# A change to a kernel

A Trainium2 kernel in Tile. Each change is traced through the code before it is run; then its result is given, and at the end why.

## The inputs

From the reference program:

~~~python
D_MODEL = 1024
BATCH = 1
SEQ = 1024
DEPTH = 1
GRID_W = 64
D_MIX = 2 * D_MODEL
SSM_HEADS = 16
SSM_HEAD_DIM = 64
D_SSM = SSM_HEADS * SSM_HEAD_DIM
SSM_GROUPS = 2
HEADS_PER_GROUP = SSM_HEADS // SSM_GROUPS
D_STATE = 128
D_CONV = 5
CHUNK = 128
CONV_DIM = D_SSM + 2 * SSM_GROUPS * D_STATE
NA_HEADS = 16
NA_HEAD_DIM = 64
D_NA = NA_HEADS * NA_HEAD_DIM
NA_MAX_ROWS = 8
NA_COLS = 16
D_FF = 4 * D_MODEL
PROJ_DIM = D_SSM + CONV_DIM + 2 * SSM_HEADS + 3 * D_NA
EPS = 1e-5
kernel_name = "hymba_ssd_natten_sqrelu_block"
_drawn_inputs = setup_inputs
def setup_inputs(seed: int = 0) -> dict:
    key = jax.random.key(seed)
    ks = jax.random.split(key, 20)
    f32 = jnp.float32
    L = DEPTH
    nrm = lambda k, shape, s: jax.random.normal(k, shape, f32) * s
    dt0 = jnp.exp(jax.random.uniform(ks[4], (L, 2, SSM_HEADS), f32, np.log(1e-3), np.log(1e-1)))
    dt_bias = dt0 + jnp.log(-jnp.expm1(-dt0))
    a_log = jnp.log(jax.random.uniform(ks[5], (L, 2, SSM_HEADS), f32, 1.0, 16.0))
    return {
        "x": jax.random.normal(ks[0], (BATCH, SEQ, D_MODEL), f32),
        "norm_mix_w": 1.0 + nrm(ks[1], (L, D_MODEL), 0.02),
        "w_in": nrm(ks[2], (L, D_MODEL, PROJ_DIM), D_MODEL ** -0.5),
        "conv_w": nrm(ks[3], (L, D_CONV, CONV_DIM), D_CONV ** -0.5),
        "conv_b": nrm(ks[6], (L, CONV_DIM), 0.02),
        "dt_bias_fwd": dt_bias[:, 0],
        "dt_bias_bwd": dt_bias[:, 1],
        "a_log_fwd": a_log[:, 0],
        "a_log_bwd": a_log[:, 1],
        "d_skip": 1.0 + nrm(ks[7], (L, SSM_HEADS), 0.02),
        "ssm_norm_w": 1.0 + nrm(ks[8], (L, D_SSM), 0.02),
        "q_norm_w": 1.0 + nrm(ks[9], (L, NA_HEAD_DIM), 0.02),
        "k_norm_w": 1.0 + nrm(ks[10], (L, NA_HEAD_DIM), 0.02),
        "rel_pos_bias": nrm(ks[11], (L, NA_HEADS, 2 * NA_MAX_ROWS - 1, 2 * NA_COLS - 1), 0.1),
        "w_out": nrm(ks[12], (L, D_MIX, D_MODEL), D_MIX ** -0.5),
        "norm_mlp_w": 1.0 + nrm(ks[13], (L, D_MODEL), 0.02),
        "w_mlp_in": nrm(ks[14], (L, D_MODEL, D_FF), D_MODEL ** -0.5),
        "w_mlp_out": nrm(ks[15], (L, D_FF, D_MODEL), D_FF ** -0.5),
    }
def setup_inputs(seed=0):
    import zlib
    import numpy as np
    out = dict(_drawn_inputs(seed))
    spreads = {}
    factors = {'norm_mix_w': 2.885,
     'conv_b': 2.881,
     'd_skip': 8.0,
     'ssm_norm_w': 5.012,
     'q_norm_w': 8.0,
     'k_norm_w': 8.0,
     'rel_pos_bias': 6.867,
     'norm_mlp_w': 3.349}
    for name, (base, spread) in spreads.items():
        noise = np.random.default_rng([zlib.crc32(name.encode()), seed]).standard_normal(out[name].shape)
        drawn = base * np.exp(spread * noise) if base else spread * noise
        out[name] = __import__('jax').numpy.asarray(drawn.astype(out[name].dtype))
    for name, factor in factors.items():
        out[name] = (out[name] * factor).astype(out[name].dtype)
    return out
~~~

## The kernel

This version passes the check below. Parts that the changes do not touch are left out, as marked.

~~~python
from contextlib import ExitStack
from functools import partial
import numpy as np
import concourse.bass as bass
import concourse.tile as tile
from concourse import mybir
from concourse._compat import with_exitstack
F32 = mybir.dt.float32
F32R = mybir.dt.float32r
BF16 = mybir.dt.bfloat16
I32 = mybir.dt.int32
AF = mybir.ActivationFunctionType
# ... lines 13 to 15 left out
P = 128
T = 1024
D = 1024
NT = T // P
KD = D // P
PROJ = 5664
OFF_Z, OFF_X, OFF_DT, OFF_Q, OFF_K, OFF_V = 0, 1024, 2560, 2592, 3616, 4640
# ... lines 23 to 25 left out
HD = 64
def shape_constants():
    i = np.arange(P)
    ident = np.eye(P, dtype=np.float32)
# ... lines 30 to 33 left out
    lmask = (i[None, :] < i[:, None]).astype(np.int32)
    qi, qj = i // 8, i % 8
    r0 = np.clip(qi - 4, 0, 8)
# ... lines 37 to 46 left out
    return cst, lmask, np.concatenate(parts, axis=1)
# ... lines 48 to 73 left out
):
    nc = tc.nc
    mul, add, sub = ALU.mult, ALU.add, ALU.subtract
    cp = ctx.enter_context(tc.tile_pool(name="cp", bufs=1))
    wp = ctx.enter_context(tc.tile_pool(name="wp", bufs=1))
    ps = ctx.enter_context(tc.tile_pool(name="ps", bufs=1, space=PSUM))
    dr = ctx.enter_context(tc.tile_pool(name="dr", bufs=1, space=DRAM))
    phase = {}
    def enter_phase(ph, i, mm, extra):
        phase["ps"] = ph.enter_context(
            tc.tile_pool(name=f"ps{i}", bufs=1, space=PSUM, reuse_waits="tile")
# ... lines 85 to 94 left out
    def ps_mm(name="mm"):
        return phase["ps"].tile([P, 512], F32, tag="mm", name=name, bufs=phase["mm"])
    def ps_tp(name="tp"):
        return ps.tile([P, 512], F32, tag="tp", name=name, bufs=2)
    def ps_s(name="s"):
        return ps.tile([P, 512], F32, tag="s", name=name, bufs=2)
    def ps_v(name="v"):
        return phase["ps"].tile([P, 512], F32, tag="v", name=name, bufs=phase["v"])
    q_dr = dr.tile([8, 4, HD, T], F32, name="q_dr")
    k_dr = dr.tile([2, 2, 4, P, T], F32, name="k_dr")
    v_dr = dr.tile([NT, P, 16, 2, HD], F32, name="v_dr")
    sz_dr = dr.tile([NT, P, D], F32, name="sz_dr")
    xs_dr = dr.tile([NT, P, D], F32, name="xs_dr")
    seg_dr = dr.tile([2, NT, P, 2, 512], F32, name="seg_dr")
    sb_dr = dr.tile([2, NT, P, 512], F32, name="sb_dr")
# ... lines 110 to 112 left out
    cum_dr = dr.tile([2, P, P], F32, name="cum_dr")
    t2_dr = dr.tile([16, 16, 8, 384], F32, name="t2_dr")
    t1_dr = dr.tile([16, 8, 31, 24], F32, name="t1_dr")
    ident = cp.tile([P, P], F32, name="ident")
    half = cp.tile([P, 8], F32, name="half")
    nc.gpsimd.memset(half, -0.5)
    def load_w(view, lo_eng, n=1024):
# ... lines 120 to 123 left out
        raw = rpool.tile(
# ... lines 125 to 137 left out
    def load_w_nat(src, r0, nk, c0, lo_eng):
        tiles = []
        for k2 in range(nk // 2):
            v = src[r0 + 256 * k2 : r0 + 256 * (k2 + 1), c0 : c0 + 512]
            tiles.append(load_w(v.rearrange("(a p) f -> p a f", p=P), lo_eng))
        def get(k):
            hi, lo = tiles[k // 2]
            s = slice((k % 2) * 512, (k % 2) * 512 + 512)
            return hi[:, s], lo[:, s]
        return get
    def load_w_col(src, c0, n, lo_eng):
        v = src[:, c0 : c0 + n]
        hi, lo = load_w(v.rearrange("(k p) f -> p k f", p=P), lo_eng, KD * n)
        def get(k):
            s = slice(k * n, (k + 1) * n)
            return hi[:, s], lo[:, s]
        return get
    def mm3(pt, ah, al, bh, bl, first, last):
        nc.tensor.matmul(pt, lhsT=ah, rhs=bh, start=first, stop=False)
        nc.tensor.matmul(pt, lhsT=ah, rhs=bl, start=False, stop=False)
        return nc.tensor.matmul(pt, lhsT=al, rhs=bh, start=False, stop=last)
    def split_to(hl, src, eng):
        nc.scalar.activation(hl[0], src, AF.Copy)
        eng.tensor_tensor(hl[1], src, hl[0].bitcast(F32), op=sub)
    def split_from_psum(hi, lo, src, scalar=None):
        if scalar is None:
            top = nc.scalar.activation(hi, src, AF.Copy)
            nc.vector.tensor_tensor(lo, src, hi.bitcast(F32), op=sub)
        else:
            top = nc.scalar.activation(hi, src, AF.Copy, scale=scalar)
            nc.vector.scalar_tensor_tensor(
                lo, src, scalar, hi.bitcast(F32), op0=mul, op1=sub
            )
        return top
# ... lines 172 to 176 left out
    def inv_rms(pool, ss, n, width, tag):
        r = pool.tile([P, width], F32, tag=tag, name=tag, bufs=2)
        nc.gpsimd.tensor_scalar(r, ss, 1.0 / n, EPS, op0=mul, op1=add)
        nc.gpsimd.tensor_tensor(r, r, half[:, 0:width], op=ALU.pow)
        return r
    with ExitStack() as ph:
        enter_phase(ph, 1, 3, 1)
        hp = ph.enter_context(tc.tile_pool(name="hp", bufs=1))
        hTh = hp.tile([P, KD, T], F32R, name="hTh")
        hTl = hp.tile([P, KD, T], F32R, name="hTl")
        sp = ph.enter_context(tc.tile_pool(name="sp", bufs=1, side="right"))
        bT = sp.tile([P, 2, T], F32, name="bT")
        cT = sp.tile([P, 2, T], F32, name="cT")
        bNh = sp.tile([P, NT, 2, P], F32R, name="bNh")
        bNl = sp.tile([P, NT, 2, P], F32R, name="bNl")
        acum = sp.tile([P, 2, NT, 16], F32, name="acum")
        c1 = sp.tile([P, 2, NT, 16], F32, name="c1")
        e1 = sp.tile([P, 2, NT, 16], F32, name="e1")
        ed = sp.tile([P, 2, NT, 16], F32, name="ed")
        wd = sp.tile([P, 2, NT, 16], F32, name="wd")
        dt = sp.tile([P, 2, NT, 16], F32, name="dt")
        rcol = cp.tile([P, NT], F32, name="rcol")
        p1 = ExitStack()
        rp = p1.enter_context(tc.tile_pool(name="rp", bufs=1, side="right", reuse_waits="tile"))
        rrow = rp.tile([P, T], F32, name="rrow")
        with ExitStack() as p0:
            xp = p0.enter_context(tc.tile_pool(name="xp", bufs=8, side="right", reuse_waits="tile"))
            ssq = rp.tile([P, NT], F32, name="ssq")
            nrow = xp.tile([KD, P], F32, name="nrow", bufs=1)
            ncol = rp.tile([P, KD], F32, name="ncol")
            xb = x[0].rearrange("(i b j) d -> i b j d", b=8, j=8)
            xts = [xp.tile([P, D], F32, tag="xt", name="xt") for _ in range(NT)]
            early = {}
            def early_w(*fts):
                for ft in fts:
                    early[ft] = load_w_col(w_in[0], OFF_X + ft * P, P, nc.gpsimd)
            nc.sync.dma_start(ident, cst_d[:, 0:P])
            nc.sync.dma_start(nrow, norm_mix_w[0].rearrange("(k p) -> k p", p=P))
            for h in range(2):
                ts = range(4 * h, 4 * h + 4)
                for g in range(2):
                    s = slice(g * 512, (g + 1) * 512)
# ... lines 219 to 222 left out
                if h == 0:
# ... lines 224 to 226 left out
                    pn = ps_tp("pn")
                    nc.tensor.transpose(pn[:, 0:KD], nrow, ident[0:KD, 0:KD])
                    nc.vector.tensor_copy(ncol, pn[:, 0:KD])
                    early_w(9, 10, 11)
                for k in range(KD):
                    pt = (ps_tp, ps_s)[k % 2]("ptn")
                    for j, t in enumerate(ts):
                        nc.tensor.transpose(
                            pt[:, j * P : (j + 1) * P], xts[t][:, k * P : (k + 1) * P], ident
                        )
                    d = (slice(None), k, slice(h * 512, (h + 1) * 512))
                    top = split_from_psum(hTh[d], hTl[d], pt, ncol[:, k : k + 1])
                with tc.issue_after(top.ins):
                    for t in ts:
                        nc.scalar.activation(
                            xts[t], xts[t], AF.Square, accum_out=ssq[:, t : t + 1]
                        )
                s = slice(4 * h, 4 * h + 4)
                nc.gpsimd.tensor_scalar(rcol[:, s], ssq[:, s], 1.0 / D, EPS, op0=mul, op1=add)
                nc.gpsimd.tensor_tensor(rcol[:, s], rcol[:, s], half[:, s], op=ALU.pow)
                dg = rp.tile([P, 4, P], F32, tag="zs", name="dg", bufs=2)
                nc.vector.tensor_tensor(
                    dg,
                    ident.unsqueeze(1).broadcast_to([P, 4, P]),
                    rcol[:, s].unsqueeze(2).broadcast_to([P, 4, P]),
                    op=mul,
# ... lines 253 to 257 left out
        nc.sync.dma_start(prow[0:60, :], conv_w[0].rearrange("k (t p) -> (k t) p", p=P))
        nc.sync.dma_start(prow[60:72, :], conv_b[0].rearrange("(t p) -> t p", p=P))
        nc.sync.dma_start(prow[72:80, :], ssm_norm_w[0].rearrange("(t p) -> t p", p=P))
        for j in range(2):
            nc.sync.dma_start(prow[80:81, j * HD : (j + 1) * HD], q_norm_w)
            nc.sync.dma_start(prow[81:82, j * HD : (j + 1) * HD], k_norm_w)
        pp = ps_tp("pp")
        nc.tensor.transpose(pp[:, 0:82], prow, ident[0:82, 0:82])
        pcol = cp.tile([P, 82], F32, name="pcol")
        nc.vector.tensor_copy(pcol, pp[:, 0:82])
        nc.vector.tensor_scalar(
            pcol[:, 80:81], pcol[:, 80:81], HD**-0.5, None, op0=mul
        )
        lmask = sp.tile([P, P], I32, name="lmask")
        nc.sync.dma_start(lmask, lmask_d)
        dsk = sp.tile([P, 16], F32, name="dsk")
        nc.sync.dma_start(dsk, d_skip.partition_broadcast(P)[:, 0, :])
        def hb(v):
# ... lines 276 to 315 stand in the diff
                    wraw, w_in[0, :, OFF_DT : OFF_DT + 32].rearrange("(k p) f -> p k f", p=P)
                )
                wdt = qp.tile([P, KD, 2, 32], F32R, tag="xn", name="wdt")
                nc.scalar.activation(wdt[:, :, 0], wraw, AF.Copy)
                nc.gpsimd.tensor_tensor(
                    wdt[:, :, 1], wraw, wdt[:, :, 0].bitcast(F32), op=sub
                )
                dtT = qp.tile([P, T], F32, tag="acc", name="dtT")
                for h in range(2):
                    pt = ps_mm("pdt")
                    s = slice(h * 512, (h + 1) * 512)
                    for k in range(KD):
                        for i, ht in enumerate((hTh, hTl)):
                            nc.tensor.matmul(
                                pt[0:64],
                                lhsT=wdt[:, k].rearrange("p a f -> p (a f)"),
                                rhs=ht[:, k, s],
                                start=k + i == 0,
                                stop=k + i == KD,
# ... lines 335 to 337 left out
                    nc.vector.tensor_tensor(g, g, from_blocks(pt[32:64, :]), op=add)
                    nc.vector.tensor_tensor(g, g, from_blocks(rrow[0:32, s]), op=mul)
                ptd = ps_tp("ptd")
                for t in range(NT):
                    nc.tensor.transpose(
                        ptd[:, t * 32 : (t + 1) * 32],
                        dtT[0:32, t * P : (t + 1) * P],
                        ident[0:32, 0:32],
                    )
                bias = qp.tile([P, 2, 16], F32, name="bias", bufs=1)
                nega = qp.tile([P, 2, 16], F32, name="nega", bufs=1)
                nc.sync.dma_start(bias[:, 0, :], dt_bias_fwd.partition_broadcast(P)[:, 0, :])
                nc.sync.dma_start(bias[:, 1, :], dt_bias_bwd.partition_broadcast(P)[:, 0, :])
                nc.sync.dma_start(nega[:, 0, :], a_log_fwd.partition_broadcast(P)[:, 0, :])
                nc.sync.dma_start(nega[:, 1, :], a_log_bwd.partition_broadcast(P)[:, 0, :])
                sm = [P, 2, NT, 16]
                def tmp(name):
                    return qp.tile(sm, F32, tag="sm" + name, name=name, bufs=1)
                def bc(a):
                    return a.unsqueeze(2).broadcast_to(sm)
                xr = tmp("xr")
                nc.vector.tensor_tensor(
# ... lines 360 to 362 left out
                    op=add,
                )
                na = tmp("na")
                nc.vector.scalar_tensor_tensor(na, xr, -1.0, xr, op0=mul, op1=ALU.min)
# ... lines 367 to 369 left out
                nc.vector.tensor_scalar(nega, nega, -1.0, None, op0=mul)
                tt = tmp("tt")
                nc.vector.tensor_scalar(tt, u, 2.0, None, op0=add)
                nc.vector.reciprocal(tt, tt)
                nc.vector.tensor_tensor(tt, tt, u, op=mul)
                t2 = tmp("t2")
                nc.vector.tensor_tensor(t2, tt, tt, op=mul)
                pl = tmp("pl")
                nc.vector.tensor_scalar(pl, t2, 1.0 / 17, None, op0=mul)
                for n in (15, 13, 11, 9, 7, 5, 3):
                    nc.vector.scalar_tensor_tensor(pl, pl, 1.0 / n, t2, op0=add, op1=mul)
                nc.vector.scalar_tensor_tensor(pl, pl, 1.0, tt, op0=add, op1=mul)
                nc.vector.tensor_scalar(xr, xr, 0.0, None, op0=ALU.max)
                nc.vector.scalar_tensor_tensor(dt, pl, 2.0, xr, op0=mul, op1=add)
                la = tmp("la")
                nc.vector.tensor_tensor(la, dt, bc(nega), op=mul)
# ... lines 386 to 391 left out
                nc.scalar.activation(ed, pcv[:, 1], AF.Exp)
                nc.vector.tensor_tensor(wd, pcv[:, 1], acum, op=sub)
                nc.scalar.activation(wd, wd, AF.Exp)
                nc.vector.tensor_tensor(wd, wd, dt, op=mul)
                nc.scalar.activation(e1, acum, AF.Exp)
                nc.vector.tensor_scalar(c1, dt, 1e-37, None, op0=ALU.max)
                nc.scalar.activation(c1, c1, AF.Ln)
                nc.vector.tensor_tensor(c1, acum, c1, op=sub)
                ptc = ps_tp("ptc")
                for d in range(2):
                    nc.tensor.transpose(ptc[:, d * P : (d + 1) * P], acum[:, d], ident)
                cum = qp.tile([P, 256], F32, name="cum", bufs=1)
                nc.vector.tensor_copy(cum, ptc[:, 0:256])
                for d in range(2):
                    nc.sync.dma_start(cum_dr[d], cum[:, d * P : (d + 1) * P])
            def xbc(fts):
                todo = []
                for ft in fts:
                    eng = nc.gpsimd if ft > 7 else nc.vector
                    get = early.get(ft) or load_w_col(w_in[0], OFF_X + ft * P, P, eng)
                    ub = qp.tile([P, T + 4], F32, tag="ub", name="ub", bufs=4)
                    nc.gpsimd.memset(ub[:, 0:2], 0.0)
                    nc.gpsimd.memset(ub[:, T + 2 : T + 4], 0.0)
                    todo.append((ft, get, ub))
                for h in range(2):
                    for ft, get, ub in todo:
                        pt = ps_mm("px")
                        proj_col(get, P, h, pt)
                        nc.vector.tensor_tensor(
# ... lines 421 to 423 left out
                            op=mul,
                        )
                for ft, get, ub in todo:
                    conv(ft, ub)
            def conv(ft, ub):
                def tap(k):
                    return pcol[:, k * 12 + ft : k * 12 + ft + 1]
                acc = qp.tile([P, T], F32, tag="acc", name="acc")
                nc.scalar.activation(
# ... lines 433 to 435 left out
                    bias=pcol[:, 60 + ft : 61 + ft],
                    scale=tap(0),
                )
                for k in range(1, 5):
                    nc.vector.scalar_tensor_tensor(
                        acc, ub[:, k : k + T], tap(k), acc, op0=mul, op1=add
                    )
                dst = acc if ft < 8 else (bT, cT)[(ft - 8) // 2][:, ft % 2, :]
                nc.scalar.activation(dst, acc, AF.Silu)
                if ft >= 10:
                    return
                xn = qp.tile([P, NT, P], F32, tag="xn", name="xn") if ft < 8 else None
                for g in range(2):
                    pt = ps_tp("ptx")
                    for j in range(4):
                        c = 4 * g + j
                        nc.tensor.transpose(
                            pt[:, j * P : (j + 1) * P],
                            dst[:, c * P : (c + 1) * P],
                            ident,
                        )
                    pv = pt.rearrange("p (j f) -> p j f", j=4)
                    if ft < 8:
                        nc.scalar.copy(xn[:, 4 * g : 4 * g + 4, :], pv)
                    else:
                        s = (slice(None), slice(4 * g, 4 * g + 4), ft - 8)
                        split_from_psum(bNh[s], bNl[s], pv)
                if ft < 8:
                    nc.sync.dma_start(
                        xs_dr[:, :, ft * P : (ft + 1) * P].rearrange("c p f -> p c f"),
                        xn,
                    )
            xbc((8, 9, 10, 11))
# ... lines 469 to 506 stand in the diff
                    pt = ps_mm("pz")
                    for k in range(KD):
# ... lines 509 to 523 stand in the diff
            nc.gpsimd.memset(zt, 0.0)
            for r0 in (0, 23):
                nc.sync.dma_start(
                    t1_dr[:, :, r0 : r0 + 8, :].rearrange("h j r c -> (h j) (r c)"), zt
                )
            for j in range(8):
                nc.sync.dma_start(t1_dr[:, j, 8:23, :], rel_pos_bias[0, :, :, 7 - j : 31 - j])
            for i in range(16):
                nc.sync.dma_start(
                    t2_dr[:, i],
                    t1_dr[:, :, 15 - i : 31 - i, :].rearrange("h j r c -> h j (r c)"),
                )
            def gated(y1, c, g):
                gs = slice(g * 512, (g + 1) * 512)
                sz = qp.tile([P, 512], F32, tag="sz", name="sz")
                nc.sync.dma_start(sz, sz_dr[c, :, gs])
                nc.vector.tensor_tensor(y1, y1, sz, op=mul)
                ss = qp.tile([P, 1], F32, tag="ss", name="ss")
                nc.scalar.activation(sz, y1, AF.Square, accum_out=ss)
                r = inv_rms(qp, ss, 512, 1, "ry")
# ... lines 544 to 584 stand in the diff
                nc.vector.scalar_tensor_tensor(
                    jk, cb, 1.0, ident, op0=mul, op1=mul, accum_out=cd
                )
                cf = qp.tile([P, 8], F32, tag="cf", name="cf")
                nc.vector.scalar_tensor_tensor(
                    cf, dt[:, 1, c, hs], cd, dsk[:, hs], op0=mul, op1=add
                )
                y1 = qp.tile([P, 512], F32, tag="y1", name="y1")
                nc.gpsimd.tensor_tensor(h8(y1), h8(xs), hb(cf), op=mul)
                for gm in gms:
# ... lines 595 to 605 stand in the diff
                with tc.issue_after(mark):
                    mm3(pS, bNh[:, c, g, :], bNl[:, c, g, :], *xhl, True, True)
                if c == 0:
                    st[g] = qp.tile([P, 512], F32, tag="st", name="st", bufs=1)
                    nc.vector.tensor_copy(st[g], pS)
                else:
# ... lines 612 to 617 stand in the diff
            def finish(c, g, xs, gms, y1, mark):
                pd = ps_v("pd")
                with tc.issue_after(mark):
                    for e in range(8):
                        nc.tensor.matmul(
                            pd[:, e * HD : (e + 1) * HD],
                            lhsT=gms[e // 4][:, e % 4, :],
                            rhs=xs[:, e * HD : (e + 1) * HD],
                            start=True,
                            stop=True,
# ... lines 628 to 709 stand in the diff
        for a, b, f, l in ((ah, bh, first, False), (ah, bl, False, False), (al, bh, False, last)):
            nc.tensor.matmul(pt, lhsT=a, rhs=b, start=f, stop=l, skip_group_check=True)
    ring = {"raw": 0, "hl": 0}
    def ring_tile(key, pools, tags, dts):
        n = ring[key]
        ring[key] += 1
        pool = pools[n % len(pools)]
        return [
            pool.tile([P, 1024], d, tag=t, name=t, bufs=pools.count(pool))
            for t, d in zip(tags, dts)
        ]
    x2_dr = dr.tile([NT, P, D], F32, name="x2_dr")
    act_dr = [dr.tile([7, P, 4, 512], F32, name=f"act_dr{i}") for i in range(4)]
    x2s = ExitStack()
    x2p = x2s.enter_context(tc.tile_pool(name="x2p", bufs=1, reuse_waits="tile"))
    x2 = x2p.tile([P, NT, D], F32, name="x2")
    b0s = ExitStack()
    with ExitStack() as ph:
        enter_phase(ph, 2, 2, 0)
        b0 = b0s.enter_context(
            tc.tile_pool(name="b0", bufs=2, side="right", reuse_waits="tile")
        )
        pa = ExitStack()
        yp, cb, yt, b1, ap = (
            pa.enter_context(
                tc.tile_pool(name=n, bufs=2, side="right", reuse_waits="tile")
# ... lines 736 to 740 left out
        def split_na(yh, yl, y, eng):
            nc.scalar.activation(yh, y, AF.Copy)
            eng.tensor_tensor(yl, y, yh.bitcast(F32), op=sub)
        def w_out_part(part, yt):
            for f in range(4 * part + len(yt), 4 * part + 4):
# ... lines 746 to 748 left out
                if f < 8:
# ... lines 750 to 754 left out
                    for h in range(2):
                        pt = ps_tp("pty")
                        for j in range(4):
                            c = 4 * h + j
                            nc.tensor.transpose(
                                pt[:, j * P : (j + 1) * P], yf[:, c * P : (c + 1) * P], ident
                            )
                        pts.append(pt)
                    for h in range(2):
                        s = slice(h * 512, (h + 1) * 512)
                        split_from_psum(
                            yh[:, s], yl[:, s], pts[h], pcol[:, 72 + f : 73 + f]
# ... lines 767 to 770 left out
                yt.append((yh, yl))
            for h, t in ((h, t) for h in range(2) for t in range(NT)):
                if t == 0:
                    get = load_w_nat(w_out[0], 512 * part, 4, 512 * h, nc.gpsimd)
                pt = ps_mm("po")
                s = slice(t * P, (t + 1) * P)
                for k in range(4):
                    yh, yl = yt[k]
                    mm3(pt, yh[:, s], yl[:, s], *get(k), k == 0, k == 3)
# ... lines 780 to 784 left out
                nc.vector.tensor_tensor(d, d, pt, op=add)
                yield
        filler = []
        done = [0]
        def fill(n=1):
            while filler and n:
                try:
                    next(filler[0])
                    n -= 1
                except StopIteration:
                    filler.pop(0)
        kls = {}
        def load_qkv(p):
            bp = (b0, b1)[p % 2]
            q = bp.tile([P, 2, T], F32R, tag="q", name="q", bufs=1)
            nc.sync.dma_start(q.bitcast(F32), q_dr[p].rearrange("(h a) d t -> (a d) h t", h=2))
            k = bp.tile([P, 2, T], F32R, tag="k", name="k", bufs=1)
            for j in range(2):
                nc.sync.dma_start(
                    k[j * HD : (j + 1) * HD].bitcast(F32), k_dr[p // 4, 0, p % 4].rearrange("(h d) t -> d h t", h=2)
                )
            if p < 2:
                kls[p] = bp.tile([P, 2, T], F32R, tag="kl", name="kl", bufs=1)
                for j in range(2):
                    nc.gpsimd.memset(kls[p][HD * (1 - j) : HD * (2 - j), j].bitcast(F32), 0.0)
            kl = kls[p % 2]
            for j in range(2):
                hp = slice(HD * j, HD * j + HD)
                nc.sync.dma_start(kl[hp, j].bitcast(F32), k_dr[p // 4, 1, p % 4, hp])
# ... lines 814 to 819 left out
        def bias_for(h):
            raw = cb.tile([P, 384], F32, tag="braw", name="braw", bufs=1)
# ... lines 822 to 835 left out
        def attend(hh, mb, q, k, kl, v, yT, den, late):
            hp = slice(HD * hh, HD * hh + HD)
            nmx = ap.tile([P, 8], F32, tag="nmx", name="nmx")
            pv = [ps_v("pv0"), None]
            def weigh(g):
                b0, b1 = max(g - 1, 0), min(g + 2, NT)
                for i in range(2):
                    c0, c1 = max(b0, 4 * i), min(b1, 4 * i + 4)
                    if c0 >= c1:
                        continue
                    first, last = g == 3 * i, g == 4 + 3 * i
# ... lines 847 to 857 left out
                    if last:
                        yo = to_grid(yT[hp], i)
# ... lines 860 to 864 left out
            for b in range(NT):
# ... lines 866 to 874 left out
                mark = nc.tensor.matmul(
# ... lines 876 to 879 left out
                nc.vector.tensor_tensor_reduce(
# ... lines 881 to 883 left out
                    scale=-1.0,
# ... lines 885 to 889 left out
                nc.scalar.activation(
# ... lines 891 to 894 left out
                    scale=-1.0,
# ... lines 896 to 919 left out
        def divide(p, yT, den):
# ... lines 921 to 927 left out
            rb = ap.tile([P, T], F32, tag="rb", name="rb", bufs=1)
# ... lines 929 to 933 left out
            for h in range(2):
                yo = to_grid(yT, h)
# ... lines 936 to 946 left out
                    hl = b0.tile([P, 2, T], F32R, tag=tag, name="hl", bufs=1)
# ... lines 948 to 952 left out
        last = []
# ... lines 954 to 969 left out
        wq, hA = (
            b0s.enter_context(tc.tile_pool(name=n, bufs=1, side="right", reuse_waits="tile"))
# ... lines 972 to 984 left out
        np_ = ph.enter_context(tc.tile_pool(name="np", bufs=2, reuse_waits="tile"))
# ... lines 986 to 988 left out
        for k2 in range(2):
            raw = wp.tile([P, 1024], F32, tag="wraw", name="wraw", bufs=2)
            r0 = 1536 + 256 * k2
# ... lines 992 to 1020 left out
        before = None
        for t in range(NT):
# ... lines 1023 to 1033 left out
            ss = np_.tile([P, 1], F32, tag="ss", name="ss")
# ... lines 1035 to 1042 left out
        return ring_tile("raw", raws, ("wraw",), (F32,))[0]
    def w_split(src, eng):
        hl = ring_tile("hl", hls, ("wh", "wl"), (F32R, F32R))
        split_to(hl, src, eng)
        return hl
    with ExitStack() as ph:
        phase["ps"] = ph.enter_context(
            tc.tile_pool(name="ps3", bufs=1, space=PSUM, reuse_waits="tile")
# ... lines 1051 to 1185 left out
    with ExitStack() as ph:
        phase["ps"] = ph.enter_context(
            tc.tile_pool(name="ps4", bufs=1, space=PSUM, reuse_waits="tile")
        )
        rb, wy, x0, ra, a2, a1, ar_ = (
            ph.enter_context(tc.tile_pool(name=n, bufs=1, side="right", reuse_waits="tile"))
            for n in ("rb", "wy", "x0", "ra", "a2", "a1", "ar")
        )
        x1, a3 = (
            ph.enter_context(tc.tile_pool(name=n, bufs=1, reuse_waits="tile")) for n in ("x1", "a3")
# ... lines 1196 to 1205 left out
                return ring_tile("raw", raw_a, ("wraw",), (F32,))[0]
            return ring_tile("rb", raw_b, ("wraw",), (F32,))[0]
# ... lines 1208 to 1219 left out
        for fb in range(4):
# ... lines 1221 to 1225 left out
            with ExitStack() as order:
                if fb == 1:
                    order.enter_context(tc.issue_after(begun.ins))
                for n in ("11", "21", "12", "22"):
                    for u in range(2):
                        r0 = (2 * fb + u) * 512 + (int(n[0]) - 1) * 256
# ... lines 1232 to 1241 left out
            X = [ps_mm("px2") for _ in range(4)]
# ... lines 1243 to 1304 left out
def kernel(**inputs):
# ... lines 1306 to 1313 left out
    for name, a in given + list(shaped):
        arrays[name] = a
        args.append(
            nc.dram_tensor(name, a.shape, mybir.dt.from_np(a.dtype), kind="ExternalInput").ap()
        )
    args.append(nc.dram_tensor("out_0_dram", (1, T, D), F32, kind="ExternalOutput").ap())
# ... lines 1320 to 1323 left out
~~~

## The check

Each version is built for the chip and then run in the instruction-level simulator with its race detector on. The run must end, and the outputs must be finite and agree with the reference within bounds. A version can fail by a data race, a semaphore race, a deadlock, NaN or inf, wrong values, a read of memory that it has not written, or a refusal by the build. The simulator fills memory that was never written with NaN and refuses most reads of bytes that still belong to an earlier tile. Tile gives a tile its slot at its first write; tiles of one tag take their slots in the order in which the code first writes them, while other ready work may be reordered; a deadlock over slots is found when the kernel is built.

## Change 1, to the kernel above

~~~diff
--- before.py
+++ after.py
@@ -276,40 +276,100 @@
             return v.unsqueeze(2).broadcast_to([P, 8, HD])
         def h8(v):
             return v.rearrange("p (e d) -> p e d", d=HD)
+        def qkv_proj(off, g):
+            get = load_w_nat(w_in[0], 0, KD, off + 512 * g, nc.vector)
+            for b in range(NT):
+                pt = ps_mm("pq")
+                for k in range(KD):
+                    s = (slice(None), k, slice(b * P, (b + 1) * P))
+                    mark = mm3(pt, hTh[s], hTl[s], *get(k), k == 0, k == KD - 1)
+                yield b, pt, rcol[:, b : b + 1], mark.ins
+        def normed(pt, rt):
+            qn = hp.tile([P, 512], F32, tag="qn", name="qn", bufs=2)
+            act = nc.scalar.activation(qn, pt, AF.Square, scale=rt)
+            ss = hp.tile([P, 8], F32, tag="sq", name="sq", bufs=2)
+            nc.vector.tensor_reduce(ss, h8(qn), axis=mybir.AxisListType.X, op=add)
+            r = inv_rms(hp, ss, HD, 8, "rq")
+            nc.vector.scalar_tensor_tensor(h8(qn), h8(pt), rt, hb(r), op0=mul, op1=mul)
+            return qn, act.ins
+        def turned_split(qn, w, mark):
+            tp = ps_tp("ptq")
+            with tc.issue_after(mark):
+                for j in range(4):
+                    s = slice(j * P, (j + 1) * P)
+                    nc.tensor.transpose(tp[:, s], qn[:, s], ident)
+            hl = hp.tile([P, 2, 512], F32R, tag="hl", name="hl", bufs=2)
+            split_from_psum(hl[:, 0], hl[:, 1], tp, w)
+            return hl.bitcast(F32).rearrange("f a (p t) -> f a p t", p=4)
+        def store_q(g, b, qn, mark):
+            hl = turned_split(qn, pcol[:, 80:81], mark)
+            s = slice(b * P, (b + 1) * P)
+            for j in range(2):
+                for a in range(2):
+                    nc.scalar.dma_start(
+                        q_dr[4 * g : 4 * g + 4, 2 * j + (a ^ j), :, s].rearrange("p d t -> d p t"),
+                        hl[j * HD : (j + 1) * HD, a],
+                    )
+        def store_k(g, b, qn, mark):
+            hl = turned_split(qn, pcol[:, 81:82], mark)
+            nc.scalar.dma_start(
+                k_dr[g, :, :, :, b * P : (b + 1) * P].rearrange("a p f t -> f (a p) t"),
+                hl.rearrange("f a p t -> f (a p) t"),
+            )
+        def qkv_units():
+            held = None
+            for g in range(2):
+                for off in (OFF_Q, OFF_K, OFF_V):
+                    for b, pt, rt, mark in qkv_proj(off, g):
+                        if held is not None:
+                            held(mark)
+                            held = None
+                        if off == OFF_V:
+                            hl = hp.tile([P, 8, 2, HD], F32R, tag="hl", name="hl", bufs=2)
+                            split_from_psum(hl[:, :, 0], hl[:, :, 1], h8(pt), rt)
+                            nc.scalar.dma_start(v_dr[b, :, 8 * g : 8 * g + 8], hl.bitcast(F32))
+                            act = None
+                        else:
+                            qn, act = normed(pt, rt)
+                            held = partial(store_q if off == OFF_Q else store_k, g, b, qn)
+                        yield mark, act
         def proj_col(get, m, h, pt):
             for k in range(KD):
                 wh, wl = get(k)
                 s = (slice(None), k, slice(h * 512, (h + 1) * 512))
                 mm3(pt[0:m, :], wh, wl, hTh[s], hTl[s], k == 0, k == KD - 1)
+        def seg_load(pool, bufs, g, c, q):
+            rb = pool.tile([P, 2, 4, P], F32, tag="rb", name="rb", bufs=bufs)
+            r0 = c * 16 + 8 * g + 4 * q
+            nc.sync.dma_start(
+                rb.rearrange("p d h s -> p d (h s)"),
+                cum_dr[:, r0 : r0 + 4, :].rearrange("d h s -> d (h s)").partition_broadcast(P),
+            )
+            return rb
+        def seg_make(rb, g, c, q):
+            h0 = 8 * g + 4 * q
+            for d in range(2):
+                nc.gpsimd.tensor_tensor(
+                    rb[:, d],
+                    rb[:, d],
+                    c1[:, d, c, h0 : h0 + 4].unsqueeze(2).broadcast_to([P, 4, P]),
+                    op=sub,
+                )
+            nc.vector.copy_predicated(
+                rb[:, 0], lmask.unsqueeze(1).broadcast_to([P, 4, P]), rb[:, 1]
+            )
+        def seg_store(rb, g, c, q):
+            nc.scalar.dma_start(seg_dr[g, c, :, q], rb[:, 0].rearrange("p h s -> p (h s)"))
+        def weighed(pool, bufs, d, c, g, xs):
+            xw = pool.tile([P, 512], F32, tag="xw", name="xw", bufs=bufs)
+            hs = slice(8 * g, 8 * g + 8)
+            nc.gpsimd.tensor_tensor(h8(xw), h8(xs), hb(wd[:, d, c, hs]), op=mul)
+            hl = [pool.tile([P, 512], F32R, tag=f"x{i}", name="xhl", bufs=bufs) for i in "hl"]
+            split_to(hl, xw, nc.vector)
+            return hl
         with p1:
             pq = ExitStack()
             qp = pq.enter_context(tc.tile_pool(name="qp", bufs=2, side="right", reuse_waits="tile"))
-            def segment(pool, bufs, g, c, q):
-                h0 = 8 * g + 4 * q
-                rb = pool.tile([P, 2, 4, P], F32, tag="rb", name="rb", bufs=bufs)
-                r0 = c * 16 + h0
-                nc.sync.dma_start(
-                    rb.rearrange("p d h s -> p d (h s)"),
-                    cum_dr[:, r0 : r0 + 4, :]
-                    .rearrange("d h s -> d (h s)")
-                    .partition_broadcast(P),
-                )
-                for d in range(2):
-                    nc.gpsimd.tensor_tensor(
-                        rb[:, d],
-                        rb[:, d],
-                        c1[:, d, c, h0 : h0 + 4].unsqueeze(2).broadcast_to([P, 4, P]),
-                        op=sub,
-                    )
-                nc.vector.copy_predicated(
-                    rb[:, 0],
-                    lmask.unsqueeze(1).broadcast_to([P, 4, P]),
-                    rb[:, 1],
-                )
-                nc.sync.dma_start(
-                    seg_dr[g, c, :, q], rb[:, 0].rearrange("p h s -> p (h s)")
-                )
-            segs = [(g, c, q) for g in range(2) for c in range(NT) for q in range(2)]
             def decays():
                 wraw = qp.tile([P, KD, 32], F32, tag="smxr", name="wraw", bufs=1)
                 nc.sync.dma_start(
@@ -469,38 +529,50 @@
             decays()
             for ft in range(8):
                 xbc((ft,))
-                segment(rp, 2, *segs.pop(0))
             pq.close()
             zp = p1.enter_context(tc.tile_pool(name="zp", bufs=2, side="right", reuse_waits="tile"))
-            sb = {}
-            def weighed(pool, bufs, d, c, g, xs):
-                xw = pool.tile([P, 512], F32, tag="xw", name="xw", bufs=bufs)
-                hs = slice(8 * g, 8 * g + 8)
-                nc.gpsimd.tensor_tensor(h8(xw), h8(xs), hb(wd[:, d, c, hs]), op=mul)
-                hl = [pool.tile([P, 512], F32R, tag=f"x{i}", name="xhl", bufs=bufs) for i in "hl"]
-                split_to(hl, xw, nc.vector)
-                return hl
-            def state_in(c, g):
-                xs = zp.tile([P, 512], F32, tag="xs", name="xs")
-                nc.sync.dma_start(xs, xs_dr[c, :, g * 512 : (g + 1) * 512])
-                return c, g, weighed(zp, 2, 1, c, g, xs)
-            def state_out(c, g, hl):
-                pS = ps_s("pS")
-                mm3(pS, bNh[:, c, g, :], bNl[:, c, g, :], *hl, True, True)
-                new = zp.tile([P, 512], F32, tag="st", name="st")
-                if g not in sb:
-                    nc.vector.tensor_copy(new, pS)
-                else:
-                    nc.gpsimd.tensor_tensor(
-                        h8(new), h8(sb[g]), hb(ed[:, 1, c, 8 * g : 8 * g + 8]), op=mul
-                    )
-                    nc.vector.tensor_tensor(new, new, pS, op=add)
-                sb[g] = new
-                nc.sync.dma_start(sb_dr[g, c - 1], new)
+            back = [(NT - 1 - n % 7, n // 7) for n in range(14)]
+            segs = [(g, c, q) for g in range(2) for c in range(NT) for q in range(2)]
+            xs_, hl_, st_, rb_, made = {}, {}, [], {}, []
+            last = {}
+            def beside(n, mark, act):
+                with tc.issue_after(act):
+                    while st_:
+                        c, g, new = st_.pop(0)
+                        nc.scalar.dma_start(sb_dr[g, c - 1], new)
+                    while made:
+                        seg_store(*made.pop(0))
+                if n - 4 in hl_:
+                    c, g = back[n - 4]
+                    hl = hl_.pop(n - 4)
+                    pS = ps_s("pS")
+                    with tc.issue_after(mark):
+                        mm3(pS, bNh[:, c, g, :], bNl[:, c, g, :], *hl, True, True)
+                    new = zp.tile([P, 512], F32, tag="st", name="st", bufs=3)
+                    if g in last:
+                        dec = ed[:, 1, c, 8 * g : 8 * g + 8]
+                        nc.gpsimd.tensor_tensor(h8(new), h8(last[g]), hb(dec), op=mul)
+                        nc.vector.tensor_tensor(new, new, pS, op=add)
+                    else:
+                        nc.vector.tensor_copy(new, pS)
+                    last[g] = new
+                    st_.append((c, g, new))
+                if n - 2 in xs_:
+                    c, g = back[n - 2]
+                    hl_[n - 2] = weighed(zp, 3, 1, c, g, xs_.pop(n - 2))
+                if n - 2 in rb_:
+                    made.append(rb_.pop(n - 2))
+                    seg_make(*made[-1])
+                if n < 14:
+                    c, g = back[n]
+                    xs_[n] = zp.tile([P, 512], F32, tag="xs", name="xs", bufs=3)
+                    nc.sync.dma_start(xs_[n], xs_dr[c, :, g * 512 : (g + 1) * 512])
+                if 0 < n < 18:
+                    sg = segs.pop(0)
+                    rb_[n] = seg_load(zp, 4, *sg), *sg
             szb = sz_dr.rearrange("c p f -> (c p) f").rearrange(
                 "(i b j) f -> i b j f", b=8, j=8
             )
-            ready = []
             for g in range(2):
                 get = load_w_nat(w_in[0], 0, KD, OFF_Z + 512 * g, nc.vector)
                 for t in range(NT):
@@ -509,15 +581,12 @@
                         s = (slice(None), k, slice(t * P, (t + 1) * P))
                         mark = mm3(pt, hTh[s], hTl[s], *get(k), k == 0, k == KD - 1)
                     zs = rp.tile([P, 512], F32, tag="zs", name="zs", bufs=2)
-                    nc.scalar.activation(zs, pt, AF.Silu, scale=rcol[:, t : t + 1])
+                    act = nc.scalar.activation(zs, pt, AF.Silu, scale=rcol[:, t : t + 1])
                     nc.scalar.dma_start(szb[:, t, :, g * 512 : (g + 1) * 512], zs)
-                    n = 8 * g + t
-                    if n > 1:
-                        with tc.issue_after(mark.ins):
-                            state_out(*ready.pop(0))
-                    if n < 14:
-                        ready.append(state_in(NT - 1 - n % 7, n // 7))
-                    segment(rp, 2, *segs.pop(0))
+                    beside(8 * g + t, mark.ins, act.ins)
+            units = qkv_units()
+            for n in range(16, 21):
+                beside(n, *next(units))
         with ExitStack() as p2:
             qp = p2.enter_context(tc.tile_pool(name="qs", bufs=2, side="right", reuse_waits="tile"))
             zt = qp.tile([P, 192], F32, tag="y1", name="zt")
@@ -544,41 +613,30 @@
                 nc.scalar.activation(y1, y1, AF.Copy, scale=r)
                 nc.scalar.dma_start(y_dr[c, :, gs], y1)
             def prepare(c, g):
-                gs = slice(g * 512, (g + 1) * 512)
                 xs = qp.tile([P, 512], F32, tag="xs", name="xs")
-                nc.sync.dma_start(xs, xs_dr[c, :, gs])
+                nc.sync.dma_start(xs, xs_dr[c, :, g * 512 : (g + 1) * 512])
                 gms = []
                 for q in range(2):
                     gm = qp.tile([P, 4, P], F32, tag=f"gm{q}", name="gm")
                     nc.sync.dma_start(gm.rearrange("p h s -> p (h s)"), seg_dr[g, c, :, q])
                     nc.scalar.activation(gm, gm, AF.Exp)
                     gms.append(gm)
-                ct = cT[:, g, c * P : (c + 1) * P]
                 chl = [qp.tile([P, P], F32R, tag=f"c{i}", name="chl") for i in "hl"]
-                split_to(chl, ct, nc.vector)
-                back = None
-                if c < NT - 1:
-                    raw = qp.tile([P, 512], F32, tag="sb", name="sb", bufs=1)
-                    nc.sync.dma_start(raw, sb_dr[g, c])
-                    back = [
-                        qp.tile([P, 512], F32R, tag=f"b{i}", name="shl", bufs=1) for i in "hl"
-                    ]
-                    split_to(back, raw, nc.vector)
-                    xhl = weighed(qp, 1, 0, c, g, xs)
-                else:
-                    xhl = None
-                return xs, gms, chl, back, xhl
-            def inside(c, g, xs, gms, chl, sts):
+                split_to(chl, cT[:, g, c * P : (c + 1) * P], nc.vector)
+                if c == NT - 1:
+                    return xs, gms, chl, None, None
+                raw = qp.tile([P, 512], F32, tag="sb", name="sb", bufs=1)
+                nc.sync.dma_start(raw, sb_dr[g, c])
+                shl = [qp.tile([P, 512], F32R, tag=f"b{i}", name="shl", bufs=1) for i in "hl"]
+                split_to(shl, raw, nc.vector)
+                return xs, gms, chl, shl, weighed(qp, 1, 0, c, g, xs)
+            def inside(c, g, xs, gms):
                 hs = slice(8 * g, 8 * g + 8)
                 cs = slice(c * P, (c + 1) * P)
                 pcb = ps_tp("pcb")
                 nc.tensor.matmul(
                     pcb[:, 0:P], lhsT=bT[:, g, cs], rhs=cT[:, g, cs], start=True, stop=True
                 )
-                pys = {}
-                for d in sts:
-                    pys[d] = ps_s("py")
-                    mm3(pys[d], *chl, *sts[d], True, True)
                 cb = pcb[:, 0:P]
                 jk = pcb[:, P : 2 * P]
                 cd = qp.tile([P, 1], F32, tag="cd", name="cd")
@@ -595,11 +653,15 @@
                     nc.vector.tensor_tensor(
                         gm, gm, cb.unsqueeze(1).broadcast_to([P, 4, P]), op=mul
                     )
-                for d in sts:
-                    yo = qp.tile([P, 512], F32, tag="yo", name="yo")
-                    nc.vector.tensor_tensor(h8(yo), h8(pys[d]), hb(e1[:, d, c, hs]), op=mul)
-                    nc.gpsimd.tensor_tensor(y1, y1, yo, op=add)
                 return y1
+            def carried(d, c, g, chl, hl, y1, mark):
+                py = ps_s("py")
+                with tc.issue_after(mark):
+                    mm3(py, *chl, *hl, True, True)
+                yo = qp.tile([P, 512], F32, tag="yo", name="yo")
+                e = e1[:, d, c, 8 * g : 8 * g + 8]
+                nc.vector.tensor_tensor(h8(yo), h8(py), hb(e), op=mul)
+                nc.gpsimd.tensor_tensor(y1, y1, yo, op=add)
             st = {}
             def carry(c, g, xhl, mark):
                 pS = ps_s("pS")
@@ -612,6 +674,7 @@
                     dec = ed[:, 0, c, 8 * g : 8 * g + 8]
                     nc.gpsimd.tensor_tensor(h8(st[g]), h8(st[g]), hb(dec), op=mul)
                     nc.vector.tensor_tensor(st[g], st[g], pS, op=add)
+            def split_state(g):
                 hl = [qp.tile([P, 512], F32R, tag=f"s{i}", name="shl", bufs=1) for i in "hl"]
                 split_to(hl, st[g], nc.vector)
                 return hl
@@ -628,82 +691,36 @@
                         )
                 nc.vector.tensor_tensor(y1, y1, pd, op=add)
                 gated(y1, c, g)
-            def qkv_proj(off, g):
-                get = load_w_nat(w_in[0], 0, KD, off + 512 * g, nc.vector)
-                for b in range(NT):
-                    pt = ps_mm("pq")
-                    for k in range(KD):
-                        s = (slice(None), k, slice(b * P, (b + 1) * P))
-                        mark = mm3(pt, hTh[s], hTl[s], *get(k), k == 0, k == KD - 1)
-                    yield b, pt, rcol[:, b : b + 1], mark.ins
-            def normed_split(pt, rt, w):
-                qn = hp.tile([P, 512], F32, tag="qn", name="qn", bufs=2)
-                nc.scalar.activation(qn, pt, AF.Square, scale=rt)
-                ss = hp.tile([P, 8], F32, tag="sq", name="sq", bufs=2)
-                nc.vector.tensor_reduce(ss, h8(qn), axis=mybir.AxisListType.X, op=add)
-                r = inv_rms(hp, ss, HD, 8, "rq")
-                nc.vector.scalar_tensor_tensor(
-                    h8(qn), h8(pt), rt, hb(r), op0=mul, op1=mul
-                )
-                tp = ps_tp("ptq")
-                for j in range(4):
-                    s = slice(j * P, (j + 1) * P)
-                    nc.tensor.transpose(tp[:, s], qn[:, s], ident)
-                hl = hp.tile([P, 2, 512], F32R, tag="hl", name="hl", bufs=2)
-                split_from_psum(hl[:, 0], hl[:, 1], tp, w)
-                return hl.bitcast(F32).rearrange("f a (p t) -> f a p t", p=4)
-            def qkv_units():
-                for g in range(2):
-                    ps4 = slice(4 * g, 4 * g + 4)
-                    for b, pt, rt, mark in qkv_proj(OFF_Q, g):
-                        hl = normed_split(pt, rt, pcol[:, 80:81])
-                        s = slice(b * P, (b + 1) * P)
-                        for j in range(2):
-                            for a in range(2):
-                                nc.scalar.dma_start(
-                                    q_dr[ps4, 2 * j + (a ^ j), :, s].rearrange("p d t -> d p t"),
-                                    hl[j * HD : (j + 1) * HD, a],
-                                )
-                        yield mark
-                    for b, pt, rt, mark in qkv_proj(OFF_K, g):
-                        hl = normed_split(pt, rt, pcol[:, 81:82])
-                        nc.scalar.dma_start(
-                            k_dr[g, :, :, :, b * P : (b + 1) * P].rearrange(
-                                "a p f t -> f (a p) t"
-                            ),
-                            hl.rearrange("f a p t -> f (a p) t"),
-                        )
-                        yield mark
-                    for b, pt, rt, mark in qkv_proj(OFF_V, g):
-                        hl = hp.tile([P, 8, 2, HD], F32R, tag="hl", name="hl", bufs=2)
-                        split_from_psum(hl[:, :, 0], hl[:, :, 1], h8(pt), rt)
-                        nc.scalar.dma_start(v_dr[b, :, 8 * g : 8 * g + 8], hl.bitcast(F32))
-                        yield mark
-            units = qkv_units()
             steps = [(c, g) for g in range(2) for c in range(NT)]
             held = prepare(*steps[0])
-            mark = next(units)
+            mark, _ = next(units)
             ahead = {}
+            made = []
             for n, (c, g) in enumerate(steps):
-                xs, gms, chl, back, xhl = held
-                sts = {}
-                if back:
-                    sts[1] = back
+                xs, gms, chl, shl, xhl = held
+                if xhl:
+                    carry(c, g, xhl, mark)
+                y1 = inside(c, g, xs, gms)
+                if shl:
+                    carried(1, c, g, chl, shl, y1, mark)
+                while made:
+                    seg_store(*made.pop(0))
+                mark, _ = next(units)
                 if c > 0:
-                    sts[0] = ahead[g]
-                y1 = inside(c, g, xs, gms, chl, sts)
+                    carried(0, c, g, chl, ahead[g], y1, mark)
+                if xhl:
+                    ahead[g] = split_state(g)
                 if n + 1 < len(steps):
                     held = prepare(*steps[n + 1])
-                mark = next(units)
-                if xhl:
-                    ahead[g] = carry(c, g, xhl, mark)
+                if segs:
+                    sg = segs.pop(0)
+                    made.append((seg_load(qp, 1, *sg), *sg))
+                    seg_make(*made[-1])
+                mark, _ = next(units)
                 finish(c, g, xs, gms, y1, mark)
-                mark = next(units)
-                if segs:
-                    segment(qp, 1, *segs.pop(0))
-                if n % 2:
-                    mark = next(units)
-            for mark in units:
+                if n % 2 and n < 14:
+                    mark, _ = next(units)
+            for _ in units:
                 pass
     ORD = (1, 2, 6, 5, 7, 3, 4)
     def chain(pt, ah, al, bh, bl, first, last):
~~~

### Trace

1. Hunks in order.
 - Hunk 1: `qkv_proj`, `normed`, `turned_split`, `store_q`, `store_k` and `qkv_units` move up. They use `hp` tags `qn`, `sq`, `rq`, `hl`, PSUM tags `mm` and `tp`, and DRAM `q_dr`, `k_dr`, `v_dr`. The transposes of a unit are deferred by one unit.
 - Hunk 1 also splits `segment` into `seg_load`, `seg_make` and `seg_store`, with tag `rb` and DRAM `cum_dr`, `seg_dr`. `weighed` moves up.
 - Hunk 2: the `segment` call leaves the `xbc` loop, and `state_in`/`state_out` become a pipelined `beside(n, mark, act)` with `zp` tags `xs`, `xw`, `xh`, `xl`, `st`, `rb`.
 - Hunk 3: the z loop calls `beside` for 0 to 15, then five q/k/v units call it for 16 to 20.
 - Hunk 4: `prepare` is rewritten and `inside` loses its state matmuls.
 - Hunk 5: `carried` is new, with PSUM tag `s` and tag `yo`.
 - Hunk 6: `split_state` leaves `carry`.
 - Hunk 7: the main loop over 16 `steps` is reordered, and segments are made inside it.

2. Deferred q/k units. `held` is called with the mark of the next unit, before that unit's `normed` takes a `qn` slot. With `bufs=2`, unit b's `qn` is read by the transposes before unit b+1's `qn` is written, so at most two live at once. The last K unit of a group is flushed on the first V unit. V leaves `held` as None, so nothing is stranded at the end.

3. `act` may be None: does `tc.issue_after(act)` ever see it? `beside` takes units 0 to 4 of `qkv_units`. The first eight units are `OFF_Q` with g=0, where `qn, act = normed(pt, rt)` gives an instruction.

4. Unit count. There are 2 × 3 × 8 = 48. Used: 5 in `beside`, 1 before the loop, 32 in the loop (two `next` per step), and 7 for odd n below 14. That is 45, so `next` never runs out, and the last three go to `for _ in units`.

5. Pipeline of `beside` for the backward states.
 - `xs` is written at n, read by `weighed` at n+2, then dropped. Three slots hold n, n-1 and n-2, and n+3 reuses one already read.
 - `hl_[n]` is made at n+2 and consumed at n+4. The matmul stands before the next `weighed` in the same call, so three slots suffice.
 - `st` for entry 13 is made at n=17 and stored at n=18.
 - `back` runs c = 7..1 for each g, so `sb_dr[g, 0..6]` is all written, which is what `prepare` reads when c < 7.
 - The matmul and the store are queued behind earlier instructions of their own engine (`mark`, `act`), so no cycle appears.

6. Slots of `rb` in `beside`. Loaded at n, `seg_make` at n+2, `seg_store` at n+3 (the `while made` at the top). The fifth load, at n+4, reuses a slot whose store is already written in the code. The last load is n=17, made at 19 and stored at 20. Since `range(16, 21)` ends at 20, nothing is left in `made` when the later `made = []` rebinds the name.

7. State handling in the main loop.
 - `carry` updates `st[g]` first, but `carried(0, ...)` reads `ahead[g]`, the split copy made in the step before.
 - `split_state` rewrites tags `sh`/`sl` (one slot) only after that read.
 - `shl` and `xhl` of step n are read by `carried(1)` and `carry` before `prepare(steps[n+1])` writes those single slots.
 - At n=7 `xhl` is None, and g=1 restarts with c == 0 writing `st[1]`.
 The order holds.

8. Operand legality: `seg_make` on GpSimd touches SBUF only, `carried` multiplies PSUM `py` on VectorE and adds SBUF tiles on GpSimd, and `normed` reads `pt` from ScalarE and VectorE. As the Trainium skill states on its PSUM page, GpSimd can never touch PSUM, and no new operand breaks that.

9. Space. `zp` is now `xs` 6 KiB, `xw` 6, `xh`+`xl` 12, `st` 6, `rb` 16, so 46 KiB per partition. It follows `pq.close()`, and the 8 KiB of `rb` in `rp` is gone. The total cannot be formed because pool lines are left out.

10. Segment supply: is every `seg_dr` block stored before `prepare` reads it? `segs` has 2 × 8 × 2 = 32 entries in order (g, c, q). `if 0 < n < 18` pops at n = 1..17, which is 17 entries: all 16 of g=0, and (1,0,0). Fifteen remain, with (1,c,q) at index 2c+q-1, from (1,0,1) at 0 to (1,7,1) at 14.

11. The old counts were 8 in `xbc`, 16 in the z loop and 8 in the steps, so the old loop had all of them done by step 7. The new loop pops one per step, index i at step i, with the store at the `while made` of step i+1.

12. Steps 0 to 6: `prepare(steps[n+1])` reads g=0 blocks, all stored in `beside`. Step 7: `prepare(0,1)` reads (1,0,0) and (1,0,1); the latter has index 0 and was stored at step 1. Step n in general needs (1,n-7,1), index 2n-14, stored at step 2n-13. The requirement is 2n-13 ≤ n, so n ≤ 13.

13. Step 13: `prepare(6,1)` needs index 12, popped at step 12 and stored at the top of step 13, above `prepare`. That just holds.

14. Step 14: `prepare(7,1)` needs (1,7,0), index 13, stored at the top of step 14, and (1,7,1), index 14. Within the step the order is
 `held = prepare(*steps[n + 1])`
 and only then
 `sg = segs.pop(0)` / `made.append((seg_load(qp, 1, *sg), *sg))`.
 So (1,7,1) is loaded and made after that `prepare`, and `seg_store` for it runs at step 15.

15. Could Tile order the read after that store? `prepare` issues `nc.sync.dma_start(gm..., seg_dr[g, c, :, q])` at step 14, before the write is traced. Dependencies follow traced order, so the later store can only be a write after that read and must wait for it. No other printed line writes `seg_dr[1, 7, :, 1]`. The read meets bytes that were never written, on every schedule.

16. What follows: the bytes that `gm` for q=1 is loaded from hold the simulator's NaN; if the run went on past that load, `nc.scalar.activation(gm, gm, AF.Exp)` would pass it on, and `finish(7, 1)` would carry it into `y_dr`. Other blocks of the same DRAM tile were written, so the tile has its place and the build has no evident cause to stop.

17. Weighing. Slots, states, deferred units and operands close. One fault is certain: the last segment, g=1, c=7, q=1, is read one step before it is stored. NaN is only its consequence, and the first event is a read of memory that was never written. The forecast is failure by that read, with NaN as the nearest other label.

Verdict before the run: it reads memory that it has not written, or goes out of bounds (chance of passing: 3 in 100).

### Result

The version produced NaN or inf.

~~~text
NonfiniteError: seg_dr_71 has 65536 nan elements, 100%
~~~

## Trying a fix

Steps 14 and 15 found it: seg_dr_71 is seg_dr, and 65536 = 128 × 512 is the whole unwritten block (1, 7, :, 1). The supply must be one entry earlier; `beside` skips n = 0, while one more at n = 18 would miss its store.

~~~diff
--- before.py
+++ after.py
@@ -568,5 +568,5 @@
                     xs_[n] = zp.tile([P, 512], F32, tag="xs", name="xs", bufs=3)
                     nc.sync.dma_start(xs_[n], xs_dr[c, :, g * 512 : (g + 1) * 512])
-                if 0 < n < 18:
+                if n < 18:
                     sg = segs.pop(0)
                     rb_[n] = seg_load(zp, 4, *sg), *sg
~~~

Eighteen segments now leave `segs` in `beside`, so fourteen remain. The last is made at step 13 and stored at the top of step 14, above the `prepare` that reads it. The load at n = 4 takes the slot stored at n = 3, so four `rb` slots suffice and no space is added. The new load at n = 0 follows the writes of `cum_dr`. A later fault could still have been hidden, but none is apparent. Chance of passing: 91 in 100.

The patched version passed the check.

The pass fits the recount: the store of (1, 7, 1) now stands in the `while made` loop of step 14, above the `prepare` that loads the block; the patched version was not run on a chip. The patch cures the fault and keeps every part of the change; the supply of segments merely runs one entry earlier throughout. Another place to mend, not run, is `0 < n < 19` together with `range(16, 22)`, whose added call would store the eighteenth segment.

## Why change 1 failed

The rule is Tile's: a dependency follows the order in which the code writes read and write, so nothing here can move a store ahead of a load of the same bytes that the code writes first. Before the change the last segment was stored in step 7, seven steps ahead of its load in step 14, and that margin protected these lines.

On a chip (not run) the load would fetch whatever that DRAM held, so `gm` for this block would be wrong: real harm, not only a checker's objection.

The trace in hindsight. Step 14 decided it, with the counts of steps 10 to 13, all of which recount correctly. Step 17 names the fault rightly, but the label that it forecast, repeated in the verdict, was false: the simulator reported the NaN contents of `seg_dr`. The message does not show that the run reached the NaN that step 16 expected in `y_dr`. Step 9's space doubt rested on left-out pool lines; the patched version keeps the same tags and buffer counts and passes, which settles it. The trace named no second fault, and the runs showed none.

To carry over. When a change alters where the blocks that a loop reads are produced, count the blocks made before the consuming loop and check, for the last step too, that each store stands in the code before the load that reads it.
